# A change to a kernel

A Trainium2 kernel in Tile for eight cores. Each change is traced through the code before it is run; then its result is given, and at the end why.

## The inputs

From the reference program:

~~~python
D_MODEL = 2048
BATCH = 1
SEQ = 256
DEPTH = 1
PLE_DIM = 256
CHUNK = 128
SGU_GROUPS = 8
SGU_GROUP_DIM = 128
SGU_WIDTH = SGU_GROUPS * SGU_GROUP_DIM
SB_HEADS = 8
SB_HEAD_DIM = 128
SB_WIDTH = SB_HEADS * SB_HEAD_DIM
Q_BLOCK = 128
FFN_HIDDEN = ((8 * D_MODEL + 3 * 256 - 1) // (3 * 256)) * 256
EPS = 1e-6
IN_COLS = 2 * SGU_WIDTH + 3 * SB_WIDTH + 2 * D_MODEL
N_MEM = 256
D_MIX = D_MODEL
D_CONV = 3 * D_MIX // 8
D_POOL = 3 * D_MIX // 8
D_XATT = D_MIX // 4
CONV_HEAD_DIM = 128
CONV_HEADS = D_CONV // CONV_HEAD_DIM
CONV_WIDTH = 3
POOL_WINDOWS = (2, 4, 8, 16)
POOL_GROUPS = len(POOL_WINDOWS)
POOL_GROUP_DIM = D_POOL // POOL_GROUPS
XATT_HEADS = 4
XATT_HEAD_DIM = D_XATT // XATT_HEADS
D_FF = ((8 * D_MODEL // 3 + 255) // 256) * 256
FFN_CONV_WIDTH = 3
D_IN = 3 * D_CONV + D_POOL + D_XATT
_drawn_inputs = setup_float32
def setup_float32(seed=0):
    out = dict(first_inputs(seed))
    for name, value in second_inputs(seed + 1).items():
        if name != "x":
            out[name + "_2"] = value
    return out
def setup_float32(seed=0):
    import zlib
    import numpy as np
    out = dict(_drawn_inputs(seed))
    spreads = {}
    factors = {'sgu_norm_g': 4.246,
     'q_norm_g': 6.023,
     'k_norm_g': 6.213,
     'ple_norm_g': 6.022,
     'g_mem_2': 8.0,
     'pool_scale_2': 8.798,
     'ffn_conv_b_2': 26.861,
     'g_ffn_2': 5.13}
    for name, (base, spread) in spreads.items():
        noise = np.random.default_rng([zlib.crc32(name.encode()), seed]).standard_normal(out[name].shape)
        drawn = base * np.exp(spread * noise) if base else spread * noise
        out[name] = __import__('jax').numpy.asarray(drawn.astype(out[name].dtype))
    for name, factor in factors.items():
        out[name] = (out[name] * factor).astype(out[name].dtype)
    return out
def setup_inputs():
    return {k: jnp.asarray(v).astype(jnp.bfloat16) for k, v in setup_float32(0).items()}
~~~

## The kernel

This version passes the check below. Parts that the changes do not touch are left out, as marked.

~~~python
from concourse import mybir
import concourse.bass as bass
import numpy as np
import ml_dtypes
AF = mybir.ActivationFunctionType
ALU = mybir.AluOpType
AX = mybir.AxisListType
BF = mybir.dt.bfloat16
F32 = mybir.dt.float32
CORES = ("core_a", "core_b", "hbm")
EPS = 1e-6
T = 128
HID = 704
SHARED = (
    ("f1", 6, ('ut', 'us', 'c1', 'c0', 'pt_', 'pT', 'xc', 'th', 'om', 'ee', 't0', 'x5', 'm4', 'qn')),
    ("f2", 5, ('plwa', 'plwb', 'ev', 'cc', 'sg', 'zc')),
    ("h5", 11, ('ym', 'qb', 'um', 'wt', 'wT', 'sq', 'qT', 'pb', 'pbT', 'mg', 'jk', 'jf', 'gvt', 'fo', 'dg', 'cv', 'Y', 'M', 'xg')),
)
def input_shard_spec():
    c = CORES
    return {
        "sgu_norm_g": (None, c, None),
        "w_s": (None, c, None, None),
        "b_s": (None, c, None),
        "w_up_a": (None, None, c),
        "w_up_b": (None, None, c),
        "w_o": (None, None, c),
        "ffn_norm_g": (None, c),
        "w_ffn_out": (None, c, None),
        "ple_norm_g": (None, c),
        "w_ple_gate": (None, None, c),
        "w_ple": (None, None, c),
        "g_mix_2": (None, c),
        "conv_w_2": (None, None, c),
        "w_out_2": (None, None, c),
        "g_ffn_2": (None, c),
        "w_down_2": (None, None, c),
        "g_final_2": (c,),
    }
def _bands():
    out = np.zeros((4, 128, 3, 128), np.float32)
    s = np.arange(128)[:, None]
    t = np.arange(128)[None, :]
    for g, k in enumerate((2, 4, 8, 16)):
        inside = (s <= t) & (s > t - k)
        out[g, :, 0, :] = inside / np.minimum(t + 1.0, k) - (s == t)
        out[g, :, 1, :] = inside / float(k) - (s == t)
        out[g, :, 2, :] = (s - 128 > t - k) / float(k)
    return out.reshape(4, 128, 384)
def kernel(tc, ins, outs):
    nc = tc.nc
    out = outs[0]
    V, S, G, P = nc.vector, nc.scalar, nc.gpsimd, nc.tensor
    groups = [list(range(8))]
# ... lines 55 to 60 left out
    with ExitStack() as es:
# ... lines 62 to 64 left out
        def sb(shape, dt=BF, name=None, tag=None, bufs=None):
            kw = {}
            for sh, n, names in SHARED:
                if name in names:
                    tag, bufs = sh, n
            if tag:
                kw["tag"] = tag
            if bufs:
                kw["bufs"] = bufs
            return pool.tile(shape, dt, name=name, **kw)
        def mmps(shape, dt=F32, name="mm"):
            return pp.tile(shape, dt, name=name, tag="mm", bufs=4)
        def tpps(shape, dt=F32, name="tp"):
            return pp.tile(shape, dt, name=name, tag="tp", bufs=2)
        def smps(shape, dt=F32, name="sm"):
            return pp.tile(shape, dt, name=name, tag="sm", bufs=2)
        stream = []
        ahead_ns = [3300]
        def wdma(o, i):
            d = nc.sync.dma_start(out=o, in_=i)
            n = 1
            for v in o.shape:
                n *= v
            run = i.shape[-1] * 2
            ns = n * 2 / 330.0 * (2 if run < 512 else 1)
            ahead = ns
            for prev, pns in reversed(stream):
                if ahead > ahead_ns[0]:
                    tc.add_manual_dep(
                        d.ins, prev.ins.name,
                        mybir.DependencyInfo(mybir.DependencyClass.Sync, mybir.DependencyReason.DATA),
                        reason="bounded weight stream",
                    )
                    break
                ahead += pns
            stream.append((d, ns))
            return d
        x_d = ins["x"][0]
        cst = sb([128, 384], name="cst")
        nc.sync.dma_start(out=cst[:], in_=consts_d[:])
        identb, upper = cst[:, 0:128], cst[:, 128:256]
        arow = sb([16, 128], name="arow")
        nc.scalar.dma_start(out=arow[:], in_=ins["attn_norm_g"][0].rearrange("(k p) -> k p", p=128))
        xt = sb([128, 2, 2048], name="xt", tag="xm")
        for h in range(2):
            wdma(xt[:, h, :], x_d[h * 128:(h + 1) * 128, :])
        pid = nc.sync.partition_id()
        gpid = nc.gpsimd.partition_id()
        R2 = sb([128, 22528], name="R2")
        gb = [sb([128, 2, 8, 256], name=f"G{i}") for i in range(3)]
        stats = {nm: sb([128, 2, 8], F32, name="St" + nm) for nm in ("x1", "x2", "x3", "x4", "fin")}
        cc = es.enter_context(tc.collective(
            replica_groups=groups, sems=32,
            shared_outs=[t[:] for t in gb] + [R2[:, 0:12288]] + [t[:] for t in stats.values()]))
        sems = iter(cc.sems)
        prowA = sb([32, 128], name="prowA")
        V.memset(prowA[:], 0.0)
        prowB = sb([80, 128], name="prowB")
        V.memset(prowB[:], 0.0)
        def prow_dma(tile, r0, n, src):
            return G.dma_start(out=tile[r0:r0 + n, 0:src.shape[-1]], in_=src)
        prow_dma(prowA, 8, 1, ins["q_norm_g"][:, :])
        prow_dma(prowA, 9, 1, ins["k_norm_g"][:, :])
        prow_dma(prowA, 10, 1, ins["sgu_norm_g"][0])
        ws_raw = sb([128, 128], name="ws_raw")
        G.dma_start(out=ws_raw[:], in_=ins["w_s"][0, 0])
        bs_bc = sb([128, 128], name="bs_bc")
        for i, nm in enumerate(("ffn_norm_g", "ple_norm_g", "g_mix_2", "g_ffn_2")):
            prow_dma(prowA, 2 * i, 2, ins[nm][0].rearrange("(k p) -> k p", p=128))
        G.dma_start(out=bs_bc[:], in_=ins["b_s"][0, 0:1, :].to_broadcast([128, 128]))
        R0 = sb([128, 22528], name="R0", tag="R0")
        wq = R0[:, 0:16 * 512].rearrange("p (k n) -> p k n", k=16)
        wu = R0[:, 8192:8192 + 2048].rearrange("p (k n) -> p k n", k=16)
# ... lines 138 to 157 left out
        for k0 in range(0, 16, 8):
            wdma(wo[:, k0:k0 + 8], ins["w_o"][0].rearrange("(k p) n -> p k n", p=128)[:, k0:k0 + 8])
        def load_ffn_in(w, src, chunks=slice(0, 5), step=4):
            r = src.rearrange("(k p) n -> p k n", p=128)
            for c0, cn, o, half in ((0, 384, 0, 0), (0, 384, 768, 1), (384, 320, 384, 0), (640, 64, 704, 1),
                                    (384, 256, 1152, 1))[chunks]:
                kn = 16 if cn < 128 else step
                for k0 in range(0, 16, kn):
                    wdma(w[:, k0:k0 + kn, o:o + cn],
                         r[:, k0:k0 + kn, bass.ds(pid * HID + half * 5632 + c0, cn)])
        def load_ffn_out(w, src):
            r = src[0:640].rearrange("(k p) n -> p k n", p=128)
            for k0 in range(5):
                wdma(w[:, k0], r[:, k0])
            wdma(w[0:64, 5], src[640:704])
        wfi = R2[:].rearrange("p (k n) -> p k n", k=16)
        ahead_ns[0] = 1300
        load_ffn_in(wfi, ins["w_ffn_in"][0], step=2)
        ones_f = sb([128, 128], F32, name="ones_f")
        V.memset(ones_f[:], 1.0)
        ones_b = sb([128, 1], name="ones_b")
        V.memset(ones_b[:], 1.0)
        mhalf = sb([128, 4], F32, name="mhalf")
        V.memset(mhalf[:], -0.5)
        identf = sb([128, 128], F32, name="identf")
        V.tensor_copy(identf[:], identb)
        masked = cst[:, 256:384]
        ga_ps = smps([128, 16], BF)
        P.transpose(ga_ps[:], arow[:], cst[0:16, 0:16])
        ga_col = sb([128, 16], F32, name="ga_col")
        V.tensor_copy(ga_col[:], ga_ps[:])
        means = []
        def rms_pow(dst, ss, n, width):
            tmp = sb([128, width], F32, name="rmstmp", tag=f"rmstmp{width}", bufs=3)
            V.tensor_scalar(tmp[:], ss, 1.0 / n, EPS, op0=ALU.mult, op1=ALU.add)
            means.append(tmp)
            G.tensor_tensor(out=dst, in0=tmp[:], in1=mhalf[:, 0:width], op=ALU.pow)
        def row_bc(rc):
            dg = sb([128, 128], F32, name="dg", tag="dg", bufs=2)
            V.tensor_scalar(dg[:], identf[:], rc[:], None, op0=ALU.mult)
            rp = smps([128, T])
            P.matmul(rp[:], ones_f[:], dg[:], start=True, stop=True)
            rb = sb([128, T], F32, name="rb", tag="rb", bufs=3)
            V.tensor_copy(rb[:], rp[:])
            return rb
        def sumsq_rows(src, junk, h):
            ss = sb([128, 1], F32, name="ss", tag="ss", bufs=4)
            if h == 0:
                S.activation(junk, src[:, h, :], AF.Square, accum_out=ss[:])
            else:
                V.scalar_tensor_tensor(junk, src[:, h, :], 1.0, src[:, h, :],
                                       op0=ALU.mult, op1=ALU.mult, accum_out=ss[:])
            rr = sb([128, 1], F32, name="rr", tag="rr", bufs=4)
            rms_pow(rr[:], ss[:], 2048, 1)
            return rr
        def transpose_rows(src, dstT, gcol, h, parts=(0, 1)):
            for b in parts:
                tp = tpps([128, 8, 128], BF)
                for j in range(8):
                    k = b * 8 + j
                    P.transpose(tp[:, j, :], src[:, h, k * 128:(k + 1) * 128], identb)
                if b == 0:
                    V.tensor_tensor(dstT[:, 0:8, h * T:(h + 1) * T], tp[:],
                                    gcol[:, 0:8].unsqueeze(2).to_broadcast([128, 8, T]), op=ALU.mult)
                else:
                    for j in range(8):
                        S.activation(dstT[:, 8 + j, h * T:(h + 1) * T], tp[:, j, :], AF.Copy,
                                     scale=gcol[:, 8 + j:9 + j])
        def bc3(ap, n):
            return ap.unsqueeze(1).to_broadcast([ap.shape[0], n, ap.shape[1]])
        class Ex:
            def __init__(self, name, i):
                self.g = gb[i]
                self.st = stats.get(name)
            def send(self, h, tile):
                sem = next(sems)
                inc = cc.remote_dma_broadcast_einops(self.g[:, h], tile, remote_sem=sem,
                                                     repeat="R p f -> S p R f")
                cc.wait_inc(sem, inc, acquire=[self.g[:, h]])
            def send_stat(self, h, tile):
                sem = next(sems)
                inc = cc.remote_dma_broadcast_einops(self.st[:, h], tile, remote_sem=sem,
                                                     repeat="R p f -> S p (R f)")
                cc.wait_inc(sem, inc, acquire=[self.st[:, h]])
            def kr(self, h):
                return self.g[:, h].rearrange("p r (a t) -> p (r a) t", a=2)
        class Rs:
            def __init__(self, i):
                self.src = gb[i]
                self.dst = gb[i + 1]
            def go(self, h):
                sem = next(sems)
                inc = cc.remote_dma_broadcast_einops(self.dst[:, h], self.src[:, h], remote_sem=sem,
                                                     rearrange="R p S f -> S p R f")
                cc.wait_inc(sem, inc, acquire=[self.dst[:, h]])
            def total(self, h):
                ps = mmps([128, 256])
                for r in range(8):
                    P.matmul(ps[:], identb, self.dst[:, h, r, :], start=(r == 0), stop=(r == 7))
                return ps
        def send_x(ex, h, xf, gcols):
            xg = sb([128, 2, T], name="xg", tag="xg", bufs=2)
            V.tensor_scalar(xg[:, 0, :], xf[:, 0, :], pc[:, gcols:gcols + 1], None, op0=ALU.mult)
            S.activation(xg[:, 1, :], xf[:, 1, :], AF.Copy, scale=pc[:, gcols + 1:gcols + 2])
            ex.send(h, xg[:].rearrange("p a t -> p (a t)"))
            sq = sb([128, 2, T], name="sq", tag="sq", bufs=2)
            S.activation(sq[:], xf[:], AF.Square)
            def stat():
                sp = smps([128, 1])
                for j in range(2):
                    P.matmul(sp[:], sq[:, j, :], ones_b[:], start=(j == 0), stop=(j == 1))
                ssb = sb([128, 1], F32, name="ssb", tag="ssb", bufs=2)
                V.tensor_copy(ssb[:], sp[:])
                ex.send_stat(h, ssb[:])
            return stat
        def rstd_of(ex, h):
            tot = sb([128, 1], F32, name="tot", tag="tot", bufs=2)
            V.tensor_reduce(tot[:], ex.st[:, h, :], axis=AX.X, op=ALU.add)
            rc = sb([128, 1], F32, name="rc", tag="rc", bufs=4)
            rms_pow(rc[:], tot[:], 2048, 1)
            return rc
        def bc3(ap, n):
            return ap.unsqueeze(1).to_broadcast([ap.shape[0], n, ap.shape[1]])
        def warm(fn):
            S.activation(wcol[:], mhalf[:, 0:1], fn)
        wcol = sb([128, 1], F32, name="wcol")
        warm(AF.Gelu_apprx_tanh)
        hT = sb([128, 16, 256], name="hT", tag="hT")
        for h in range(2):
            transpose_rows(xt, hT, ga_col, h)
        ex1 = Ex("y", 0)
        rx = [sumsq_rows(xt, gb[2][:, h].rearrange("p r f -> p (r f)"), h) for h in range(2)]
        xms = means[-2:]
        HS = [slice(0, T), slice(T, 2 * T)]
        ps1 = [mmps([128, 512]) for h in range(2)]
        rbx = sb([128, 256], F32, name="rbx")
        for k0 in range(0, 16, 4):
            for h in range(2):
                for k in range(k0, k0 + 4):
                    P.matmul(ps1[h][:], hT[:, k, HS[h]], wq[:, k, :], start=(k == 0), stop=(k == 15))
            if k0 == 8:
                for h in range(2):
                    dg = sb([128, 128], F32, name="dg", tag="dg", bufs=2)
                    V.tensor_scalar(dg[:], identf[:], rx[h][:], None, op0=ALU.mult)
                    rp = smps([128, T])
                    P.matmul(rp[:], ones_f[:], dg[:], start=True, stop=True)
# ... lines 304 to 322 left out
        def gates(j, ks):
            if pg[j // 2] is None:
                pg[j // 2] = mmps([128, 2, 256])
            for k in ks:
                P.matmul(pg[j // 2][:, j % 2, :], wg[:, k, j * 128:(j + 1) * 128], hT[:, k, :],
                         start=(k == 0), stop=(k == 15))
        gvt, qn, vn, tq, qT, z, th, tw, py, pm, rqk = [[None, None] for _ in range(11)]
        Y = [sb([128, 2, T], name="Y", tag="Y", bufs=2) for h in range(2)]
# ... lines 331 to 336 left out
            jk = sb([128, 2, 128], name="jk", tag="jk", bufs=2)
# ... lines 338 to 349 left out
        def att_values(h):
            V.tensor_scalar(va[:, h, :], ps1[h][:, 256:384], rx[h][:], None, op0=ALU.mult)
        def gate_values(h):
            gvt[h] = sb([128, 128], F32, name="gvt", tag="gvt", bufs=2)
            S.activation(gvt[h][:], ps1[h][:, 384:512], AF.Gelu_apprx_tanh, scale=rx[h][:])
            jv = sb([128, 128], name="jv", tag="jv", bufs=2)
            S.activation(jv[:], gvt[h][:], AF.Square, accum_out=ssv[:, h:h + 1])
        def gate_norm():
            rms_pow(rv[:], ssv[:], 128, 2)
            for h in range(2):
                vn[h] = sb([128, 128], name="vn", tag="vn", bufs=2)
                V.tensor_scalar(vn[h][:], gvt[h][:], rv[:, h:h + 1], None, op0=ALU.mult)
        def transpose_qk(h):
            tq[h] = tpps([128, 2, 128])
            for j in range(2):
                P.transpose(tq[h][:, j, :], qn[h][:, j, :], identf[:])
            qT[h] = sb([128, T], F32, name="qT", tag="qT", bufs=2)
            S.copy(qT[h][:], tq[h][:, 0, :])
            V.tensor_scalar(kTs[:, HS[h]], tq[h][:, 1, :], gqk[:], None, op0=ALU.mult)
        def scores(h):
            nk = (h + 1) * 128
            z[h] = tpps([128, 256])
            P.matmul(z[h][:, nk - 128:nk], identb, masked, start=True, stop=False)
            P.matmul(z[h][:, nk - 128:nk], qT[h][:], kTs[:, nk - 128:nk], start=False, stop=True)
            if h:
                P.matmul(z[h][:, 0:128], qT[h][:], kTs[:, 0:128], start=True, stop=True)
            th[h] = sb([128, 256], F32, name="th", tag="th", bufs=2)
            S.activation(th[h][:, 0:nk], z[h][:, 0:nk], AF.Tanh, scale=0.5)
        def gate_mix(h):
            pm[h] = smps([128, T])
            P.matmul(pm[h][:], vn[h][:], wsT[:], start=True, stop=True)
# ... lines 381 to 388 left out
            wt = sb([128, 256], name="wt", tag="wt", bufs=2)
# ... lines 390 to 393 left out
        def mix_values(h):
            wT = sb([128, 2, 128], name="wT", tag="wT", bufs=2)
            V.tensor_copy(wT[:, 0:h + 1, :], tw[h][:, 0:h + 1, :])
            py[h] = smps([128, T])
            for j in range(h + 1):
                P.matmul(py[h][:], va[:, j, :], wT[:, j, :], start=(j == 0), stop=(j == h))
            S.copy(Y[h][:, 1, :], py[h][:])
        def spatial(h):
            ym = sb([128, T], F32, name="ym", tag="ym", bufs=2)
            V.scalar_tensor_tensor(ym[:], pm[h][:], pc[:, 10:11], bs_bc[:], op0=ALU.mult, op1=ALU.add)
            V.tensor_tensor(Y[h][:, 0, :], ym[:], ut[:, HS[h]], op=ALU.mult)
        ex2 = Ex("m", 1)
        pu = mmps([128, 256])
        def project_u(ks):
            for k in ks:
                P.matmul(pu[:], wu[:, k, :], hT[:, k, :], start=(k == 0), stop=(k == 15))
# ... lines 410 to 441 left out
        ex3 = Ex("x1", 2)
# ... lines 443 to 465 left out
            mg = sb([128, 2, T], name="mg", tag="mg", bufs=2)
# ... lines 467 to 470 left out
        for h in range(2):
            g = ex2.kr(h)
            ps = mmps([128, 2, T])
            for j in range(2):
                for k in range(16):
# ... lines 476 to 479 left out
            xf = sb([128, 2, T], F32, name=f"x1{h}", tag=f"xf{h}", bufs=2)
            V.scalar_tensor_tensor(xf[:], ps[:], 0.5, xr[h][:], op0=ALU.mult, op1=ALU.add)
            x1.append(xf)
            stat = send_x(ex3, h, xf, 0)
        stat()
        R1b = R1
        wfo = R1b[:].rearrange("p (k n) -> p k n", k=6)
        ahead_ns[0] = 2400
        load_ffn_out(wfo, ins["w_ffn_out"][0])
        mem = sb([128, 2, 2048], name="mem", tag="xm")
        for h in range(2):
            wdma(mem[:, h, :], ins["mem_2"][0, h * 128:(h + 1) * 128, :])
        R0b = sb([128, 22528], name="R0b", tag="R0")
        wup = R0b[:].rearrange("p (k n) -> p k n", k=16)
        load_ffn_in(wup, ins["w_up_2"][0], slice(0, 2))
        def hid_cols(w, k, kind, i):
            o = {"g": 0, "m": 640, "u": 768}[kind] + i * 128
            return w[:, k, o:o + 128]
        GROUPS = ([("g", 0), ("g", 1), ("g", 2)], [("u", 0), ("u", 1), ("u", 2)],
                  [("g", 3), ("g", 4), ("m", 0)], [("u", 3), ("u", 4)])
        def load_late_params():
            prow_dma(prowB, 0, 16, ins["g_mem_2"][0].rearrange("(k p) -> k p", p=128))
            prow_dma(prowB, 16, 3, ins["conv_w_2"][0])
            prow_dma(prowB, 19, 8, ins["pool_scale_2"][0].rearrange("(k p) -> k p", p=96))
            for j in range(4):
                src = ins["ffn_conv_w_2"][0, j] if j < 3 else ins["ffn_conv_b_2"][0]
                for half in range(2):
                    G.dma_start(
                        out=prowB[27 + 11 * j + 5 * half:32 + 11 * j + 5 * half, :],
                        in_=src[bass.ds(gpid * HID + half * 5632, 640)].rearrange("(k p) -> k p", p=128))
                    G.dma_start(
                        out=prowB[37 + 11 * j:38 + 11 * j, 64 * half:64 * half + 64],
                        in_=src[bass.ds(gpid * HID + half * 5632 + 640, 64)].unsqueeze(0))
            gfin = sb([128, 256], name="gfin")
            G.dma_start(out=gfin[:], in_=ins["g_final_2"][:].unsqueeze(0).to_broadcast([128, 256]))
            return gfin
        def ffn_up_group(w, g, blocks):
            ps = mmps([128, len(blocks), T])
            for bi, (kind, i) in enumerate(blocks):
                for k in range(16):
                    P.matmul(ps[:, bi, :], hid_cols(w, k, kind, i), g[:, k, :], start=(k == 0), stop=(k == 15))
            return ps
        act1 = [sb([128, 6, T], name=f"act{h}") for h in range(2)]
        for h in range(2):
            V.memset(act1[h][64:128, 5, :], 0.0)
        rb4 = [None, None]
        gfin = None
        sg4 = [None, None]
        late = []
        for gi, blocks in enumerate(GROUPS):
            n = len(blocks)
            for h in range(2):
                act = act1[h]
                ps = ffn_up_group(wfi, ex3.kr(h), blocks)
                if gi == 0:
                    rb4[h] = row_bc(rstd_of(ex3, h))
                    if h:
                        gfin = load_late_params()
                ev = sb([128, 3, T], F32, name="ev", tag="ev", bufs=3)
                V.tensor_tensor(ev[:, 0:n, :], ps[:], bc3(rb4[h][:], n), op=ALU.mult)
                while late:
                    late.pop()()
                if gi in (0, 2):
                    sg = sg4[h] = sb([128, 3, T], F32, name="sg", tag="sg", bufs=2)
                    if gi == 2:
                        um = sb([64, T], F32, name="um", tag="um", bufs=2)
                        S.copy(um[:], ev[64:128, 2, :])
                        S.activation(sg[0:64, 2, :], ev[0:64, 2, :], AF.Silu)
                        S.activation(sg[:, 0:2, :], ev[:, 0:2, :], AF.Silu)
                        def edge(act=act, sg=sg, um=um):
                            V.tensor_tensor(act[0:64, 5, :], sg[0:64, 2, :], um[:], op=ALU.mult)
                        late.append(edge)
                    else:
                        S.activation(sg[:], ev[:], AF.Silu)
                else:
                    b0 = 0 if gi == 1 else 3
                    V.tensor_tensor(act[:, b0:b0 + n, :], sg4[h][:, 0:n, :], ev[:, 0:n, :], op=ALU.mult)
        R2b = R2
        wpg = R2b[:, 0:4096].rearrange("p (k n) -> p k n", k=16)
        wpl = R2b[:, 4096:4608].rearrange("p (k n) -> p k n", k=2)
        wi2 = R2b[:, 4608:4608 + 8192].rearrange("p (k n) -> p k n", k=16)
        wkv = R2b[:, 12800:12800 + 3072].rearrange("p (k n) -> p k n", k=16)
        wo2 = R2b[:, 15872:15872 + 4096].rearrange("p (r a n) -> p r a n", r=8, a=2)
        wpr = R2b[:, 19968:19968 + 2048].rearrange("p (r n) -> p r n", r=8)
        for k0 in range(0, 16, 8):
            wdma(wpg[:, k0:k0 + 8], ins["w_ple_gate"][0].rearrange("(k p) n -> p k n", p=128)[:, k0:k0 + 8])
        wdma(wpl[:], ins["w_ple"][0].rearrange("(k p) n -> p k n", p=128))
        pt_ = sb([128, 2, 256], name="pt_")
        wdma(pt_[:], ins["p"][0, 0].rearrange("(h p) n -> p h n", p=128))
        kv = ins["w_kv_2"][0].rearrange("(k p) n -> p k n", p=128)
        wdma(wkv[:, :, 0:128], kv[:, :, bass.ds((pid // 2) * 128, 128)])
        wdma(wkv[:, :, 128:192], kv[:, :, bass.ds(pid * 64 + 512, 64)])
        i2 = ins["w_in_2"][0].rearrange("(k p) n -> p k n", p=128)
        for k0 in range(0, 16, 8):
            for j in range(4):
                wdma(wi2[:, k0:k0 + 8, j * 96:(j + 1) * 96], i2[:, k0:k0 + 8, bass.ds(pid * 96 + 768 * j, 96)])
            wdma(wi2[:, k0:k0 + 8, 384:512], i2[:, k0:k0 + 8, bass.ds((pid // 2) * 128 + 3072, 128)])
        o2 = ins["w_out_2"][0]
        wdma(wo2[0:96, :, 0, :], o2[0:768].rearrange("(r p) n -> p r n", p=96))
        for a in range(2):
            wdma(wo2[96:128, :, a, :], o2[1536:2048].rearrange("(r a p) n -> a p r n", p=32, a=2)[a])
        wdma(wpr[0:96], o2[768:1536].rearrange("(r p) n -> p r n", p=96))
        plw = [sb([96, 4, 192], name="plw" + c) for c in "ab"]
        for i in range(2):
            wdma(plw[i][:], ins["pool_w_2"][0, 2 * i:2 * i + 2].rearrange("g (i p) d -> p (g i) d", p=96))
        band = sb([128, 3, 128], name="band")
        wdma(band[:], bands_d[:].rearrange("g s n -> (g s) n")[bass.ds((pid // 2) * 128, 128), :]
             .rearrange("s (a t) -> s a t", a=3))
        load_ffn_in(wup, ins["w_up_2"][0], slice(2, 5))
        mT = sb([128, 16, 256], name="mT", tag="hT")
        pB_ps = smps([128, 80], BF)
        P.transpose(pB_ps[:], prowB[:], cst[0:80, 0:80])
        pcB = sb([128, 80], F32, name="pcB")
        V.tensor_copy(pcB[:], pB_ps[:])
        rm = [sumsq_rows(mem, mT[:, 8 * h:8 * h + 8, :].rearrange("p k t -> p (k t)"), h) for h in range(2)]
        for h in range(2):
            V.tensor_scalar(mem[:, h, :], mem[:, h, :], rm[h][:], None, op0=ALU.mult)
        rs1 = Rs(0)
        ex5 = Ex("x2", 2)
        def ffn_out_q(h, q):
            flat = rs1.src[:, h].rearrange("p s (a t) -> p (s a) t", a=2)
            ps = mmps([128, 4, T])
            for b in range(4):
                c0 = (q * 4 + b) * 128
                for k in range(6):
                    P.matmul(ps[:, b, :], wfo[:, k, c0:c0 + 128], act1[h][:, k, :],
                             start=(k == 0), stop=(k == 5))
            if q % 2 == 0:
                S.copy(flat[:, q * 4:q * 4 + 4, :], ps[:])
            else:
                V.tensor_copy(flat[:, q * 4:q * 4 + 4, :], ps[:])
            if q == 3:
                rs1.go(h)
        x2 = []
        def x2_of(h):
            xf = sb([128, 2, T], F32, name=f"x2{h}", tag=f"xf{h}", bufs=2)
            V.tensor_tensor(xf[:], x1[h][:], rs1.total(h)[:].rearrange("p (a t) -> p a t", a=2), op=ALU.add)
            x2.append(xf)
            return send_x(ex5, h, xf, 2)
        for q in range(4):
            ffn_out_q(0, q)
            transpose_rows(mem, mT, pcB[:, 0:16], q // 2, (q % 2,))
        for q in range(3):
            ffn_out_q(1, q)
        stat = x2_of(0)
        ffn_out_q(1, 3)
        stat()
        R1c = R1
        wdn = R1c[:].rearrange("p (r k n) -> p r k n", r=8, k=6)
        V.memset(wdn[64:128, :, 5, :], 0.0)
        dsrc = ins["w_down_2"][0].rearrange("(r k) n -> r k n", r=8)
        for r in range(8):
            wdma(wdn[:, r, 0:5], dsrc[r, 0:640].rearrange("(k p) n -> p k n", p=128))
        wdma(wdn[0:64, :, 5], dsrc[:, 640:704].rearrange("r p n -> p r n"))
        pT = sb([128, 2, 256], name="pT")
        tp = tpps([128, 2, 2, 128], BF)
        for h in range(2):
            for j in range(2):
                P.transpose(tp[:, j, h, :], pt_[:, h, j * 128:(j + 1) * 128], identb)
        S.copy(pT[:], tp[:].rearrange("p j h t -> p j (h t)"))
        ps = mmps([128, 256])
        for k in range(16):
            P.matmul(ps[:], wkv[:, k, 0:128], mT[:, k, :], start=(k == 0), stop=(k == 15))
        kT2 = sb([128, 256], F32, name="kT2")
        S.copy(kT2[:], ps[:])
        pleh = sb([128, 2, 256], name="pleh")
        ps = mmps([128, 2, 256])
        for j in range(2):
            for k in range(2):
                P.matmul(ps[:, j, :], wpl[:, k, j * 128:(j + 1) * 128], pT[:, k, :], start=(k == 0), stop=(k == 1))
        S.mul(pleh[:], ps[:], 0.5)
        v2 = sb([128, 2, 64], name="v2")
        ps = mmps([128, 2, 64])
        for h in range(2):
            for k in range(16):
                P.matmul(ps[:, h, :], mT[:, k, HS[h]], wkv[:, k, 128:192], start=(k == 0), stop=(k == 15))
        S.copy(v2[:], ps[:])
        stat = x2_of(1)
        def fold_pool():
            pwT = sb([96, 2, 8, 96], name="pwT", tag="xm")
            for dh in range(2):
                tp = tpps([96, 8, 96], BF)
                for gi in range(8):
                    P.transpose(tp[:, gi, :], plw[gi // 4][:, gi % 4, dh * 96:(dh + 1) * 96], cst[0:96, 0:96])
                for g4 in range(4):
                    V.tensor_scalar(pwT[:, dh, 2 * g4:2 * g4 + 2, :], tp[:, 2 * g4:2 * g4 + 2, :],
                                    pcB[0:96, 19 + 2 * g4 + dh:20 + 2 * g4 + dh], None, op0=ALU.mult)
            for g4 in range(4):
                ps = mmps([96, 2, 256])
                for i in range(2):
                    for dh in range(2):
                        P.matmul(ps[:, i, :], pwT[:, dh, 2 * g4 + i, :], wpr[0:96, 2 * g4 + dh, :],
                                 start=(dh == 0), stop=(dh == 1))
                S.copy(wo2[0:96, 2 * g4:2 * g4 + 2, 1, :], ps[:])
        ex6 = Ex("x3", 0)
        x3 = []
        stat1 = stat
        for h in range(2):
            g = ex5.kr(h)
            ps = mmps([128, 2, T])
            for j in range(2):
                for k in range(16):
                    P.matmul(ps[:, j, :], wpg[:, k, j * 128:(j + 1) * 128], g[:, k, :],
                             start=(k == 0), stop=(k == 15))
            rb = row_bc(rstd_of(ex5, h))
            t0 = sb([128, 2, T], F32, name="t0", tag="t0", bufs=2)
            V.tensor_tensor(t0[:], ps[:], bc3(rb[:], 2), op=ALU.mult)
            S.activation(t0[:], t0[:], AF.Tanh, scale=0.5)
            stat1()
            V.scalar_tensor_tensor(t0[:], t0[:], 1.0, pleh[:, :, HS[h]], op0=ALU.add, op1=ALU.mult)
            xf = sb([128, 2, T], F32, name=f"x3{h}", tag=f"xf{h}", bufs=2)
            V.tensor_tensor(xf[:], t0[:], x2[h][:], op=ALU.add)
            x3.append(xf)
            stat1 = send_x(ex6, h, xf, 4)
# ... lines 694 to 698 left out
        for h in range(2):
# ... lines 700 to 703 left out
            qb = sb([128, T], F32, name="qb", tag="qb", bufs=2)
# ... lines 705 to 710 left out
            rc = rstd_of(ex6, h)
            psc = mmps([96, 3, T])
            def conv_group(j):
                for k in range(16):
                    P.matmul(psc[:, j, :], wi2[:, k, j * 96:(j + 1) * 96], g[:, k, :], start=(k == 0), stop=(k == 15))
            conv_group(1)
            sc_ps = tpps([128, 256])
            P.matmul(sc_ps[:], qb[:], kT2[:], start=True, stop=True)
            mx = sb([128, 1], F32, name="mx", tag="mx", bufs=2)
            V.tensor_reduce(mx[:], sc_ps[:], axis=AX.X, op=ALU.max)
            scl = sb([128, 1], F32, name="scl", tag="scl", bufs=2)
            V.tensor_scalar(scl[:], rc[:], 128.0 ** -0.5, None, op0=ALU.mult)
            nmx = sb([128, 1], F32, name="nmx", tag="nmx", bufs=2)
            V.tensor_scalar(nmx[:], mx[:], scl[:], -1.0, op0=ALU.mult, op1=ALU.mult)
            ee = sb([128, 256], F32, name="ee", tag="ee", bufs=2)
            sm = sb([128, 1], F32, name="smx", tag="smx", bufs=2)
            S.activation(ee[:], sc_ps[:], AF.Exp, scale=scl[:], bias=nmx[:], accum_out=sm[:])
            rb = row_bc(rc)
            V.tensor_scalar(pvn[h][:], pspv[:], rc[:], None, op0=ALU.mult)
            conv_group(2)
            rsm = sb([128, 1], F32, name="rsm", tag="rsm", bufs=2)
            V.reciprocal(rsm[:], sm[:])
            pb = sb([128, 256], name="pb", tag="pb", bufs=2)
            V.tensor_scalar(pb[:], ee[:], rsm[:], None, op0=ALU.mult)
            M = sb([128, 2, T], name="M", tag="M", bufs=2)
            pl = smps([96, T])
            P.matmul(pl[:], pvn[h][:], band[:, h, :], start=True, stop=(h == 0))
            if h:
                P.matmul(pl[:], pvn[0][:], band[:, 2, :], start=False, stop=True)
            tp = tpps([128, 2, 128], BF)
            for j in range(2):
                P.transpose(tp[:, j, :], pb[:, j * 128:(j + 1) * 128], identb)
            S.copy(M[0:96, 1, :], pl[:])
            pbT = sb([128, 2, 128], name="pbT", tag="pbT", bufs=2)
            S.copy(pbT[:], tp[:])
            zc = sb([96, 2, T], F32, name="zc", tag="zc", bufs=2)
# ... lines 747 to 750 left out
            cv = sb([96, T], F32, name="cv", tag="cv", bufs=2)
# ... lines 752 to 766 left out
        ex8 = Ex("x4", 2)
# ... lines 768 to 794 left out
        BI = {("g", i): i for i in range(5)}
# ... lines 796 to 799 left out
        def send_act(h, a):
            sem = next(sems)
            inc = cc.remote_dma_broadcast_einops(
                actg[:, h, a], act2[h][:, 3 * a:3 * a + 3, :].rearrange("p k t -> p (k t)"), remote_sem=sem,
                repeat="R p f -> S p R f")
            cc.wait_inc(sem, inc, acquire=[actg[:, h, a]])
        late = []
        rb9 = [None, None]
        for h in range(2):
            g = ex8.kr(h)
            act = act2[h]
            o = 2 + h * T
            sg = None
            for gi, blocks in enumerate(GROUPS):
                n = len(blocks)
                ps = ffn_up_group(wup, g, blocks)
                if (h, gi) == (0, 0):
                    rb9[0] = row_bc(rstd_of(ex8, 0))
                if (h, gi) == (0, 2):
                    rb9[1] = row_bc(rstd_of(ex8, 1))
                b0 = BI[blocks[0]]
                nb = n - 1 if gi == 2 else n
                V.tensor_tensor(yb[:, b0:b0 + nb, o:o + T], ps[:, 0:nb, :], bc3(rb9[h][:], nb), op=ALU.mult)
                if gi == 2:
                    V.tensor_tensor(yb[:, 10, o:o + T], ps[:, 2, :], rb9[h][:], op=ALU.mult)
                while late:
                    late.pop()()
                c = sb([128, 3, T], F32, name="cc", tag="cc", bufs=2)
                c1 = sb([128, 3, T], name="c1", tag="c1", bufs=2)
                c0 = sb([128, 3, T], name="c0", tag="c0", bufs=2)
                for bi, blk in enumerate(blocks):
                    b = BI[blk]
                    S.activation(c[:, bi, :], yb[:, b, o:o + T], AF.Identity,
                                 scale=pcB[:, 49 + b:50 + b], bias=pcB[:, 60 + b:61 + b])
                    V.tensor_scalar(c1[:, bi, :], yb[:, b, o - 1:o - 1 + T], pcB[:, 38 + b:39 + b], None, op0=ALU.mult)
                    V.tensor_scalar(c0[:, bi, :], yb[:, b, o - 2:o - 2 + T], pcB[:, 27 + b:28 + b], None, op0=ALU.mult)
                V.tensor_tensor(c1[:, 0:n, :], c1[:, 0:n, :], c0[:, 0:n, :], op=ALU.add)
                V.tensor_tensor(c[:, 0:n, :], c[:, 0:n, :], c1[:, 0:n, :], op=ALU.add)
                if gi in (0, 2):
                    sg = sb([128, 3, T], F32, name="sg", tag="sg", bufs=2)
                    if gi == 2:
                        um = sb([64, T], F32, name="um", tag="um", bufs=2)
                        S.copy(um[:], c[64:128, 2, :])
                        S.activation(sg[0:64, 2, :], c[0:64, 2, :], AF.Silu)
                        S.activation(sg[:, 0:2, :], c[:, 0:2, :], AF.Silu)
                        def edge(act=act, sg=sg, um=um):
                            V.tensor_tensor(act[0:64, 5, :], sg[0:64, 2, :], um[:], op=ALU.mult)
                        late.append(edge)
# ... lines 848 to 853 left out
        exf = Ex("fin", 2)
        def down(h):
            ps = mmps([128, 256])
            n = 0
            for a in range(2):
                for r in range(8):
                    for i in range(3):
                        k = 3 * a + i
                        P.matmul(ps[:], actg[:, h, a, r, i * T:(i + 1) * T], wdn[:, r, k, :],
                                 start=(n == 0), stop=(n == 47))
                        n += 1
            x5 = sb([128, 256], F32, name="x5", tag="x5", bufs=2)
            V.tensor_tensor(x5[:], ps[:], x4t[h][:], op=ALU.add)
            fo = sb([128, 256], name="fo", tag="fo", bufs=2)
            V.tensor_tensor(fo[:], x5[:], gfin[:], op=ALU.mult)
            exf.send(h, fo[:])
            jf = sb([128, 256], name="jf", tag="jf", bufs=2)
            ssf = sb([128, 1], F32, name="ssf", tag="ssf", bufs=2)
            S.activation(jf[:], x5[:], AF.Square, accum_out=ssf[:])
            exf.send_stat(h, ssf[:])
        def write_half(h):
            rc = rstd_of(exf, h)
            ob = sb([128, 2048], name=f"ob{h}", tag=("xm", "hT")[h])
            V.tensor_scalar(ob[:], exf.g[:, h].rearrange("p r f -> p (r f)"), rc[:], None, op0=ALU.mult)
            nc.sync.dma_start(out=out[0, h * 128:(h + 1) * 128, :], in_=ob[:])
        down(0)
        down(1)
        write_half(0)
        write_half(1)
~~~

## The check

Each version is built for the chip and then run in the instruction-level simulator with its race detector on. The run must end, and the outputs must be finite and agree with the reference within bounds. A version can fail by a data race, a semaphore race, a deadlock, NaN or inf, wrong values, a read of memory that it has not written, or a refusal by the build. The simulator fills memory that was never written with NaN and refuses most reads of bytes that still belong to an earlier tile. Tile gives a tile its slot at its first write; tiles of one tag take their slots in the order in which the code first writes them, while other ready work may be reordered; a deadlock over slots is found when the kernel is built.

## Change 1, to the kernel above

~~~diff
--- before.py
+++ after.py
@@ -14,7 +14,7 @@
 SHARED = (
     ("f1", 6, ('ut', 'us', 'c1', 'c0', 'pt_', 'pT', 'xc', 'th', 'om', 'ee', 't0', 'x5', 'm4', 'qn')),
     ("f2", 5, ('plwa', 'plwb', 'ev', 'cc', 'sg', 'zc')),
-    ("h5", 11, ('ym', 'qb', 'um', 'wt', 'wT', 'sq', 'qT', 'pb', 'pbT', 'mg', 'jk', 'jf', 'gvt', 'fo', 'dg', 'cv', 'Y', 'M', 'xg')),
+    ("h5", 10, ('ym', 'qb', 'um', 'wt', 'wT', 'sq', 'qT', 'pb', 'pbT', 'mg', 'jk', 'jf', 'gvt', 'fo', 'dg', 'cv', 'Y', 'M', 'xg')),
 )
 def input_shard_spec():
     c = CORES
@@ -31,6 +31,8 @@
         "w_ple_gate": (None, None, c),
         "w_ple": (None, None, c),
         "g_mix_2": (None, c),
+        "g_mem_2": (None, c),
+        "w_kv_2": (None, c, None),
         "conv_w_2": (None, None, c),
         "w_out_2": (None, None, c),
         "g_ffn_2": (None, c),
@@ -113,9 +115,11 @@
         R2 = sb([128, 22528], name="R2")
         gb = [sb([128, 2, 8, 256], name=f"G{i}") for i in range(3)]
         stats = {nm: sb([128, 2, 8], F32, name="St" + nm) for nm in ("x1", "x2", "x3", "x4", "fin")}
+        KV = 388
+        kvr = sb([128, 4096], name="kvr")
         cc = es.enter_context(tc.collective(
-            replica_groups=groups, sems=32,
-            shared_outs=[t[:] for t in gb] + [R2[:, 0:12288]] + [t[:] for t in stats.values()]))
+            replica_groups=groups, sems=33,
+            shared_outs=[t[:] for t in gb] + [R2[:, 0:12288], kvr[:]] + [t[:] for t in stats.values()]))
         sems = iter(cc.sems)
         prowA = sb([32, 128], name="prowA")
         V.memset(prowA[:], 0.0)
@@ -172,7 +176,9 @@
             wdma(w[0:64, 5], src[640:704])
         wfi = R2[:].rearrange("p (k n) -> p k n", k=16)
         ahead_ns[0] = 1300
-        load_ffn_in(wfi, ins["w_ffn_in"][0], step=2)
+        load_ffn_in(wfi, ins["w_ffn_in"][0], slice(0, 3), step=2)
+        ahead_ns[0] = 3300
+        load_ffn_in(wfi, ins["w_ffn_in"][0], slice(3, 5))
         ones_f = sb([128, 128], F32, name="ones_f")
         V.memset(ones_f[:], 1.0)
         ones_b = sb([128, 1], name="ones_b")
@@ -194,7 +200,7 @@
             G.tensor_tensor(out=dst, in0=tmp[:], in1=mhalf[:, 0:width], op=ALU.pow)
         def row_bc(rc):
             dg = sb([128, 128], F32, name="dg", tag="dg", bufs=2)
-            V.tensor_scalar(dg[:], identf[:], rc[:], None, op0=ALU.mult)
+            V.tensor_scalar(dg[:], identf[:], rc, None, op0=ALU.mult)
             rp = smps([128, T])
             P.matmul(rp[:], ones_f[:], dg[:], start=True, stop=True)
             rb = sb([128, T], F32, name="rb", tag="rb", bufs=3)
@@ -282,7 +288,7 @@
             S.activation(wcol[:], mhalf[:, 0:1], fn)
         wcol = sb([128, 1], F32, name="wcol")
         warm(AF.Gelu_apprx_tanh)
-        hT = sb([128, 16, 256], name="hT", tag="hT")
+        hT = kvr[:].rearrange("p (k t) -> p k t", k=16)
         for h in range(2):
             transpose_rows(xt, hT, ga_col, h)
         ex1 = Ex("y", 0)
@@ -483,22 +489,21 @@
             stat = send_x(ex3, h, xf, 0)
         stat()
         R1b = R1
+        mkv = sb([128, 4096], name="mkv", tag="xm")
+        wkv = mkv[:, 0:2048].rearrange("p (k n) -> p k n", k=2)
+        memc = mkv[:, 2048:2560].rearrange("p (h n) -> p h n", h=2)
+        wdma(wkv[:], ins["w_kv_2"][0].rearrange("(k p) n -> p k n", p=128))
+        wdma(memc[:], ins["mem_2"][0].rearrange("(h p) n -> p h n", p=128)[:, :, bass.ds(pid * 256, 256)])
         wfo = R1b[:].rearrange("p (k n) -> p k n", k=6)
         ahead_ns[0] = 2400
         load_ffn_out(wfo, ins["w_ffn_out"][0])
-        mem = sb([128, 2, 2048], name="mem", tag="xm")
-        for h in range(2):
-            wdma(mem[:, h, :], ins["mem_2"][0, h * 128:(h + 1) * 128, :])
-        R0b = sb([128, 22528], name="R0b", tag="R0")
-        wup = R0b[:].rearrange("p (k n) -> p k n", k=16)
-        load_ffn_in(wup, ins["w_up_2"][0], slice(0, 2))
         def hid_cols(w, k, kind, i):
             o = {"g": 0, "m": 640, "u": 768}[kind] + i * 128
             return w[:, k, o:o + 128]
         GROUPS = ([("g", 0), ("g", 1), ("g", 2)], [("u", 0), ("u", 1), ("u", 2)],
                   [("g", 3), ("g", 4), ("m", 0)], [("u", 3), ("u", 4)])
         def load_late_params():
-            prow_dma(prowB, 0, 16, ins["g_mem_2"][0].rearrange("(k p) -> k p", p=128))
+            prow_dma(prowB, 0, 2, ins["g_mem_2"][0].rearrange("(k p) -> k p", p=128))
             prow_dma(prowB, 16, 3, ins["conv_w_2"][0])
             prow_dma(prowB, 19, 8, ins["pool_scale_2"][0].rearrange("(k p) -> k p", p=96))
             for j in range(4):
@@ -532,7 +537,7 @@
                 act = act1[h]
                 ps = ffn_up_group(wfi, ex3.kr(h), blocks)
                 if gi == 0:
-                    rb4[h] = row_bc(rstd_of(ex3, h))
+                    rb4[h] = row_bc(rstd_of(ex3, h)[:])
                     if h:
                         gfin = load_late_params()
                 ev = sb([128, 3, T], F32, name="ev", tag="ev", bufs=3)
@@ -558,17 +563,13 @@
         wpg = R2b[:, 0:4096].rearrange("p (k n) -> p k n", k=16)
         wpl = R2b[:, 4096:4608].rearrange("p (k n) -> p k n", k=2)
         wi2 = R2b[:, 4608:4608 + 8192].rearrange("p (k n) -> p k n", k=16)
-        wkv = R2b[:, 12800:12800 + 3072].rearrange("p (k n) -> p k n", k=16)
-        wo2 = R2b[:, 15872:15872 + 4096].rearrange("p (r a n) -> p r a n", r=8, a=2)
-        wpr = R2b[:, 19968:19968 + 2048].rearrange("p (r n) -> p r n", r=8)
+        wo2 = R2b[:, 15904:15904 + 4096].rearrange("p (r a n) -> p r a n", r=8, a=2)
+        wpr = R2b[:, 20000:20000 + 2048].rearrange("p (r n) -> p r n", r=8)
         for k0 in range(0, 16, 8):
             wdma(wpg[:, k0:k0 + 8], ins["w_ple_gate"][0].rearrange("(k p) n -> p k n", p=128)[:, k0:k0 + 8])
         wdma(wpl[:], ins["w_ple"][0].rearrange("(k p) n -> p k n", p=128))
         pt_ = sb([128, 2, 256], name="pt_")
         wdma(pt_[:], ins["p"][0, 0].rearrange("(h p) n -> p h n", p=128))
-        kv = ins["w_kv_2"][0].rearrange("(k p) n -> p k n", p=128)
-        wdma(wkv[:, :, 0:128], kv[:, :, bass.ds((pid // 2) * 128, 128)])
-        wdma(wkv[:, :, 128:192], kv[:, :, bass.ds(pid * 64 + 512, 64)])
         i2 = ins["w_in_2"][0].rearrange("(k p) n -> p k n", p=128)
         for k0 in range(0, 16, 8):
             for j in range(4):
@@ -585,15 +586,59 @@
         band = sb([128, 3, 128], name="band")
         wdma(band[:], bands_d[:].rearrange("g s n -> (g s) n")[bass.ds((pid // 2) * 128, 128), :]
              .rearrange("s (a t) -> s a t", a=3))
-        load_ffn_in(wup, ins["w_up_2"][0], slice(2, 5))
-        mT = sb([128, 16, 256], name="mT", tag="hT")
-        pB_ps = smps([128, 80], BF)
-        P.transpose(pB_ps[:], prowB[:], cst[0:80, 0:80])
+        R0b = sb([128, 22528], name="R0b", tag="R0")
+        wup = R0b[:].rearrange("p (k n) -> p k n", k=16)
+        load_ffn_in(wup, ins["w_up_2"][0])
         pcB = sb([128, 80], F32, name="pcB")
-        V.tensor_copy(pcB[:], pB_ps[:])
-        rm = [sumsq_rows(mem, mT[:, 8 * h:8 * h + 8, :].rearrange("p k t -> p (k t)"), h) for h in range(2)]
-        for h in range(2):
-            V.tensor_scalar(mem[:, h, :], mem[:, h, :], rm[h][:], None, op0=ALU.mult)
+        kvp = mkv[:, 2560:2560 + 512].rearrange("p (k t) -> p k t", k=2)
+        kvs = R2[:, 12800:12800 + 8 * KV].rearrange("p (r f) -> p r f", r=8)
+        kvd = kvr[:, 0:8 * KV].rearrange("p (r f) -> p r f", r=8)
+        def mem_transpose():
+            pB_ps = smps([128, 80], BF)
+            P.transpose(pB_ps[:], prowB[:], cst[0:80, 0:80])
+            V.tensor_copy(pcB[:], pB_ps[:])
+            mss = sb([128, 2], F32, name="mss")
+            mjk = sb([128, 256], name="mjk", tag="cv", bufs=2)
+            for h in range(2):
+                S.activation(mjk[:], memc[:, h, :], AF.Square, accum_out=mss[:, h:h + 1])
+            V.tensor_copy(kvs[:, :, 384:388], mss[:].bitcast(BF).unsqueeze(1).to_broadcast([128, 8, 4]))
+            tp = tpps([128, 2, 256], BF)
+            for k in range(2):
+                for h in range(2):
+                    P.transpose(tp[:, k, HS[h]], memc[:, h, k * 128:(k + 1) * 128], identb)
+            for k in range(2):
+                V.tensor_scalar(kvp[:, k, :], tp[:, k, :], pcB[:, k:k + 1], None, op0=ALU.mult)
+        def mem_keys(pair):
+            ps = mmps([128, 2, 256])
+            for i in range(2):
+                for k in range(2):
+                    P.matmul(ps[:, i, :], wkv[:, k, (2 * pair + i) * 128:(2 * pair + i + 1) * 128], kvp[:, k, :],
+                             start=(k == 0), stop=(k == 1))
+            dst = kvs[:, 4 * pair:4 * pair + 4, 0:256].rearrange("p (i c) t -> p i c t", c=2)
+            for c in range(2):
+                (S.copy if c else V.tensor_copy)(dst[:, :, c, :], ps[:])
+        def mem_values(h):
+            ps = mmps([128, 512])
+            for k in range(2):
+                P.matmul(ps[:], kvp[:, k, HS[h]], wkv[:, k, 512:1024], start=(k == 0), stop=(k == 1))
+            (S.copy if h else V.tensor_copy)(kvs[:, :, 256 + 64 * h:320 + 64 * h],
+                                             ps[:].rearrange("p (r f) -> p r f", r=8))
+        def mem_send():
+            sem = next(sems)
+            inc = cc.remote_dma_broadcast_einops(kvd, kvs, remote_sem=sem, rearrange="R p S f -> S p R f")
+            cc.wait_inc(sem, inc, acquire=[kvd])
+        def mem_finish():
+            ps = mmps([128, 384])
+            for r in range(8):
+                P.matmul(ps[:], identb, kvd[:, r, 0:384], start=(r == 0), stop=(r == 7))
+            mst = sb([128, 2], F32, name="mst")
+            V.tensor_reduce(mst[:], kvd[:, :, 384:388].bitcast(F32).rearrange("p r h -> p h r"), axis=AX.X, op=ALU.add)
+            rm = sb([128, 2], F32, name="rm")
+            rms_pow(rm[:], mst[:], 2048, 2)
+            for h in range(2):
+                V.tensor_scalar(v2[:, h, :], ps[:, 256 + 64 * h:320 + 64 * h], rm[:, h:h + 1], None, op0=ALU.mult)
+                rb = row_bc(rm[:, h:h + 1])
+                V.tensor_tensor(kT2[:, HS[h]], ps[:, HS[h]], rb[:], op=ALU.mult)
         rs1 = Rs(0)
         ex5 = Ex("x2", 2)
         def ffn_out_q(h, q):
@@ -618,9 +663,15 @@
             return send_x(ex5, h, xf, 2)
         for q in range(4):
             ffn_out_q(0, q)
-            transpose_rows(mem, mT, pcB[:, 0:16], q // 2, (q % 2,))
-        for q in range(3):
-            ffn_out_q(1, q)
+        mem_transpose()
+        ffn_out_q(1, 0)
+        mem_keys(0)
+        mem_keys(1)
+        ffn_out_q(1, 1)
+        mem_values(0)
+        mem_values(1)
+        mem_send()
+        ffn_out_q(1, 2)
         stat = x2_of(0)
         ffn_out_q(1, 3)
         stat()
@@ -637,23 +688,15 @@
             for j in range(2):
                 P.transpose(tp[:, j, h, :], pt_[:, h, j * 128:(j + 1) * 128], identb)
         S.copy(pT[:], tp[:].rearrange("p j h t -> p j (h t)"))
-        ps = mmps([128, 256])
-        for k in range(16):
-            P.matmul(ps[:], wkv[:, k, 0:128], mT[:, k, :], start=(k == 0), stop=(k == 15))
-        kT2 = sb([128, 256], F32, name="kT2")
-        S.copy(kT2[:], ps[:])
         pleh = sb([128, 2, 256], name="pleh")
         ps = mmps([128, 2, 256])
         for j in range(2):
             for k in range(2):
                 P.matmul(ps[:, j, :], wpl[:, k, j * 128:(j + 1) * 128], pT[:, k, :], start=(k == 0), stop=(k == 1))
         S.mul(pleh[:], ps[:], 0.5)
+        kT2 = sb([128, 256], F32, name="kT2")
         v2 = sb([128, 2, 64], name="v2")
-        ps = mmps([128, 2, 64])
-        for h in range(2):
-            for k in range(16):
-                P.matmul(ps[:, h, :], mT[:, k, HS[h]], wkv[:, k, 128:192], start=(k == 0), stop=(k == 15))
-        S.copy(v2[:], ps[:])
+        mem_finish()
         stat = x2_of(1)
         def fold_pool():
             pwT = sb([96, 2, 8, 96], name="pwT", tag="xm")
@@ -681,7 +724,7 @@
                 for k in range(16):
                     P.matmul(ps[:, j, :], wpg[:, k, j * 128:(j + 1) * 128], g[:, k, :],
                              start=(k == 0), stop=(k == 15))
-            rb = row_bc(rstd_of(ex5, h))
+            rb = row_bc(rstd_of(ex5, h)[:])
             t0 = sb([128, 2, T], F32, name="t0", tag="t0", bufs=2)
             V.tensor_tensor(t0[:], ps[:], bc3(rb[:], 2), op=ALU.mult)
             S.activation(t0[:], t0[:], AF.Tanh, scale=0.5)
@@ -725,7 +768,7 @@
             ee = sb([128, 256], F32, name="ee", tag="ee", bufs=2)
             sm = sb([128, 1], F32, name="smx", tag="smx", bufs=2)
             S.activation(ee[:], sc_ps[:], AF.Exp, scale=scl[:], bias=nmx[:], accum_out=sm[:])
-            rb = row_bc(rc)
+            rb = row_bc(rc[:])
             V.tensor_scalar(pvn[h][:], pspv[:], rc[:], None, op0=ALU.mult)
             conv_group(2)
             rsm = sb([128, 1], F32, name="rsm", tag="rsm", bufs=2)
@@ -814,9 +857,9 @@
                 n = len(blocks)
                 ps = ffn_up_group(wup, g, blocks)
                 if (h, gi) == (0, 0):
-                    rb9[0] = row_bc(rstd_of(ex8, 0))
+                    rb9[0] = row_bc(rstd_of(ex8, 0)[:])
                 if (h, gi) == (0, 2):
-                    rb9[1] = row_bc(rstd_of(ex8, 1))
+                    rb9[1] = row_bc(rstd_of(ex8, 1)[:])
                 b0 = BI[blocks[0]]
                 nb = n - 1 if gi == 2 else n
                 V.tensor_tensor(yb[:, b0:b0 + nb, o:o + T], ps[:, 0:nb, :], bc3(rb9[h][:], nb), op=ALU.mult)
@@ -871,11 +914,12 @@
             ssf = sb([128, 1], F32, name="ssf", tag="ssf", bufs=2)
             S.activation(jf[:], x5[:], AF.Square, accum_out=ssf[:])
             exf.send_stat(h, ssf[:])
+        obs = sb([128, 2, 2048], name="obs", tag="xm")
         def write_half(h):
             rc = rstd_of(exf, h)
-            ob = sb([128, 2048], name=f"ob{h}", tag=("xm", "hT")[h])
-            V.tensor_scalar(ob[:], exf.g[:, h].rearrange("p r f -> p (r f)"), rc[:], None, op0=ALU.mult)
-            nc.sync.dma_start(out=out[0, h * 128:(h + 1) * 128, :], in_=ob[:])
+            ob = obs[:, h, :]
+            V.tensor_scalar(ob, exf.g[:, h].rearrange("p r f -> p (r f)"), rc[:], None, op0=ALU.mult)
+            nc.sync.dma_start(out=out[0, h * 128:(h + 1) * 128, :], in_=ob)
         down(0)
         down(1)
         write_half(0)
~~~

### Trace

1. The hunks, in order.
- `SHARED`: `h5` goes from 11 to 10 slots.
- Shard spec: `g_mem_2` becomes 256 values per core and `w_kv_2` becomes 256 rows per core.
- Collective: new `kvr` [128, 4096], added to `shared_outs`; `sems` 32 to 33.
- `load_ffn_in(wfi, ...)` is split in two calls with another `ahead_ns`.
- `row_bc` takes an AP; five printed callers add `[:]`.
- `hT` becomes a view of `kvr`; tag `hT` loses its printed tiles.
- `mem`, `mT` and the old `wkv` give way to `mkv` (tag `xm`), holding `wkv`, `memc` and `kvp`.
- `wup` loads later; `prowB` receives two rows of `g_mem_2`.
- `wo2` and `wpr` move up 32 columns in `R2`; `kvs` takes 12800 to 15904.
- New `mem_transpose`, `mem_keys`, `mem_values`, `mem_send` and `mem_finish`.
- `obs` [128, 2, 2048], tag `xm`, replaces `ob0` and `ob1`.

2. Does the split weight load still cover `wfi`? `slice(0, 3)` and `slice(3, 5)` make the same five chunks. Each manual dependency points to an earlier stream entry, so no cycle arises.

3. Bounds. In `mkv`, `wkv` is 0:2048 (2 x 1024), `memc` 2048:2560 and `kvp` 2560:3072, all inside 4096. In `R2`, `wi2` ends at 4608 + 8192 = 12800, `kvs` ends at 12800 + 8 x 388 = 15904, `wo2` ends at 20000 and `wpr` at 22048, below 22528. `kvd` uses 3104 of 4096 columns. No overlap.

4. Is the weight view right? `ins["w_kv_2"][0]` is now [256, 1024]; with p=128 that is k=2. `memc` takes columns `bass.ds(pid * 256, 256)` of all 256 memory rows. Core r therefore holds slice r of the contraction in weight, gain and memory alike. `pcB[:, k:k + 1]` for k = 0, 1 is the transpose of `prowB` rows 0 and 1, which `prow_dma(prowB, 0, 2, ...)` fills. Rows 2 to 15 stay zero from the memset. This agrees.

5. Key placement. `mem_keys(pair)` makes heads 2*pair + i. `dst[:, i, c, :]` is row 4*pair + 2i + c. First trip: pair 0, i 0, c 0 gives row 0, head 0. Last: pair 1, i 1, c 1 gives row 7, head 3. The old code used `(pid // 2) * 128`, and 7 // 2 = 3. Values: row r takes columns 512 + 64r, as before. The two key groups in one bank run to completion one after the other, so the second start clears bits that nobody needs again.

6. Do ScalarE and VectorE collide on the `mem_keys` bank? Both copies read the same `ps`. The Trainium skill says two engines on one bank and quadrant raise an error even for reads, but Tile tracks bank overlap and serializes such pairs. Closed by `ps` being one tile.

7. Can a peer's `mem_send` overwrite this core's `hT` while it is still read? The send reads `kvs`, whose columns 12800:15904 lie in `wfi` at k = 9 to 11 (12800 = 9 x 1408 + 128). Writing `kvs` must wait for `ffn_up_group(wfi, ex3.kr(h), blocks)` for both h, which read every core's x1. A core sends x1 for h=1 only after its q, k, v, u and gate results, which consume all its `hT` reads. Part of that chain (the gate mix) is left out, but x1 is built from `ps` and `xr`, and `ps` from the gathered `m`. The order holds through the x1 exchange.

8. Semaphores. Printed and implied sends: y 2, m 2, x1 4, rs1 2, x2 4, x3 4, x4 4, activations 4, fin 4, which is 30; left-out sends would supply 2 more. One new `next(sems)` matches 32 to 33. `cc.wait_inc(sem, inc, acquire=[kvd])` precedes `mem_finish`'s reads of `kvd`.

9. Slots. `xm` runs `xt`, `mkv`, `pwT`, `obs`. The last reads of `mkv` are in `mem_values`, and `fold_pool` is defined only after that. `obs` is first written in `write_half(0)`. With ten `h5` slots, at most pairs of `gvt`, `qT`, `wt`, `wT` and `Y` would be expected alive, and their consumers do not all need a further `h5` tile at once; `qT` is finished before `wT` and `Y`. Parts of that phase are left out, but no printed line makes a cycle. `mjk` is not a name in `SHARED`, so its tag `cv` is a separate pool of 2 x 512 bytes, against 512 bytes released by `h5`. `kvr` replaces `hT` at 8192 bytes. The growth is small and the total cannot be formed.

10. `mem_finish` arithmetic. `ps` sums columns 0:384 over r = 0..7. `kT2` multiplies keys by a row-broadcast rstd per token, and `v2` by a per-partition rstd. The statistic at 384:388 starts at byte 768 of a 776-byte row, both multiples of 4, so the fp32 view is aligned. `tensor_reduce` over r gives [128, 2]. `kT2` and `v2` are created before the call.

11. How does the statistic get into `kvs`? `V.tensor_copy(kvs[:, :, 384:388], mss[:].bitcast(BF).unsqueeze(1).to_broadcast([128, 8, 4]))`. `mss` is fp32; each value is presented as two bf16 elements. The upper half is an ordinary finite bf16. The lower half is 16 mantissa bits read as sign, 8 exponent bits and 7 mantissa bits.

12. Can the lower half be a non-finite bf16? Its exponent field is all ones when bits 7 to 14 of the fp32 word are ones, about one value in 256 if those bits are spread evenly. `mss` sums 256 squares of bf16 numbers; for sums near 256 the fp32 step is 2^-15, and squares of values below one fall on finer grids, so the low bits fill. There are 128 x 2 values per core and 2048 over eight cores, so about 8 patterns are expected, nearly all NaN. The chance of none is about e^-8.

13. Does the copy stay a byte move? The Trainium skill says VectorE computes in fp32 and converts stream elements, with raw bits only in bit-vector mode; `tensor_copy` on bf16 operands is not shown as such. So the copy's input and output contain NaN as typed values. If the payload survives or is quieted, the reassembled fp32 changes by under 1 percent, so the numerical result would survive. The NaN on the way is nevertheless real, and the check names NaN or inf as a failure.

14. Does NaN reach arithmetic? `P.matmul(ps[:], identb, kvd[:, r, 0:384], ...)` stops before column 384, and the reduction uses `.bitcast(F32)`, which sees finite sums. Outputs would be finite. Only the `tensor_copy` writes, and the bf16 broadcast then carries, elements that read as NaN.

15. Weighing. Layout, ordering, semaphores and slots close on the printed lines. The remaining fault is the fp32 statistic copied as bf16 halves: NaN patterns are almost certain across eight cores, at an instruction early in the memory path. It fails if non-finite values are examined per instruction, and it would be harmless if only outputs were. The forecast is NaN or inf on the way, with a sizeable chance of passing.

Verdict before the run: it produces NaN or inf (chance of passing: 42 in 100).

### Result

The version produced NaN or inf.

~~~text
concourse.bass_interp.WorkerFailure: Worker process crashed during simulation: 1 (exit code 1), 4 (exit code 1), 5 (exit code 1), 6 (exit code 1), 7 (exit code 1), 8 (exit code 1)
Worker 1 raised bass_rust.NonfiniteError: mss_1338 has 24 nan elements, 0.5859375%
(The other workers' errors are in this exception's `raised`, and on stderr.)
~~~

## Trying a fix

Step 12 found it: worker 1's `mss_1338` is `mss` read as bf16. Its 24 NaN elements, 0.5859375%, are of 128 x 8 x 4 = 4096, hence three halves repeated eight times. The repair sends typed bf16 sums, keeping NaN-patterned halves out of `mem_send` too.

~~~diff
--- before.py
+++ after.py
@@ -116,5 +116,5 @@
         gb = [sb([128, 2, 8, 256], name=f"G{i}") for i in range(3)]
         stats = {nm: sb([128, 2, 8], F32, name="St" + nm) for nm in ("x1", "x2", "x3", "x4", "fin")}
-        KV = 388
+        KV = 386
         kvr = sb([128, 4096], name="kvr")
         cc = es.enter_context(tc.collective(
@@ -602,5 +602,5 @@
             for h in range(2):
                 S.activation(mjk[:], memc[:, h, :], AF.Square, accum_out=mss[:, h:h + 1])
-            V.tensor_copy(kvs[:, :, 384:388], mss[:].bitcast(BF).unsqueeze(1).to_broadcast([128, 8, 4]))
+            V.tensor_copy(kvs[:, :, 384:386], mss[:].unsqueeze(1).to_broadcast([128, 8, 2]))
             tp = tpps([128, 2, 256], BF)
             for k in range(2):
@@ -633,5 +633,5 @@
                 P.matmul(ps[:], identb, kvd[:, r, 0:384], start=(r == 0), stop=(r == 7))
             mst = sb([128, 2], F32, name="mst")
-            V.tensor_reduce(mst[:], kvd[:, :, 384:388].bitcast(F32).rearrange("p r h -> p h r"), axis=AX.X, op=ALU.add)
+            V.tensor_reduce(mst[:], kvd[:, :, 384:386].rearrange("p r h -> p h r"), axis=AX.X, op=ALU.add)
             rm = sb([128, 2], F32, name="rm")
             rms_pow(rm[:], mst[:], 2048, 2)
~~~

Every element is now a finite bf16 sum, and all 386 columns of each sent row are written. Eight rows end at 15888, below `wo2`. Rounding each partial sum costs at most about 0.2 percent, roughly 0.1 percent after the power of -0.5, which the bounds should admit. The main risk is a second fault the crash hid, such as an unordered push into `kvr` while `hT` is read. Chance of passing: 77 in 100.

The patched version passed the check.

The run confirms that typed bf16 sums pass; it was not on a chip. It does not test the `KV` hunk alone, nor what the old halves would have done in `mem_send`. The patch cures the fault: no bit halves are left to copy. The try understated the rounding: with 7 stored mantissa bits, rounding to the nearest bf16 costs up to 2^-8, about 0.4 percent, of a partial sum, and roughly 0.2 percent after the power of -0.5. The patch gives up fp32 precision in the partial sums of squares; the single exchange and the sharded keys and values stay. No other printed line splits fp32 words this way.

## Why change 1 failed

The deciding rule is that the check examines what a copy reads at the dtype through which it is accessed, so a finite fp32 word fails once a copy reads it through a bf16 view that shows a non-finite half. The rule comes from the message. Before the change, `sumsq_rows` kept the memory statistic in the fp32 tile `ss` on each core, and `send_stat` moved the statistics in `stats` between fp32 tiles, so no such view existed.

On a chip only the checker objects, likely: VectorE's conversion could at most change a NaN's half, the low 16 mantissa bits of the fp32 word, under 1 percent of the sum, and `.bitcast(F32)` reads finite words again (not run).

The trace in hindsight. Steps 11 and 12 decided it, and both hold. Their rate predicts about one bad half per core, against three on the reported one. The result settles the doubt left in step 15: a non-finite operand is refused even though the later fp32 reduction would be finite. Step 7 rested partly on the left-out gate mix, step 8 on guessed left-out sends, and step 9 on left-out slot use; the patched version passes with those parts unchanged.

To carry over. When a change moves fp32 data through a bf16 view with a typed copy, check whether the low halves can have an all-ones exponent field, because the simulator judges what such a copy reads at its viewed dtype.
